# Issuing queue for the small norm-weight vector loads at kernel start

A Trainium2 kernel in raw Bass, reviewed for correctness before it was run.

## The reference

~~~python
import jax, jax.numpy as jnp
from jax import lax
import numpy as np
D_MODEL = 1024
BATCH = 1
SEQ = 256
DEPTH = 1
MEM_LEN = 256
EPS = 1e-6
HG_HEADS = 4
HG_FDIM = 128
HG_IDIM = 128
HG_WIDTH = HG_HEADS * HG_IDIM
GLA_HEADS = 4
GLA_KDIM = 64
GLA_VDIM = 128
GLA_WIDTH = GLA_HEADS * GLA_VDIM
GLA_GATE_RANK = 16
GLA_GATE_NORMALIZER = 16.0
MIX_WIDTH = HG_WIDTH + GLA_WIDTH
CHUNK = 64
IN_SPLITS = (HG_HEADS * HG_FDIM,
             HG_HEADS * HG_FDIM,
             HG_WIDTH,
             HG_WIDTH,
             GLA_HEADS * GLA_KDIM,
             GLA_HEADS * GLA_KDIM,
             GLA_WIDTH,
             GLA_WIDTH,
             GLA_GATE_RANK)
IN_WIDTH = sum(IN_SPLITS)
XA_HEADS = 4
XA_HDIM = D_MODEL // XA_HEADS
N_EXPERTS = 32
TOP_K = 4
D_EXPERT = D_MODEL
SWIGLU_LIMIT = 7.0
SWIGLU_ALPHA = 1.702
MOE_BLOCK = 256
kernel_name = "hybrid_hgrn2_gla_xattn_moe"
def rmsnorm(x, w):
    xf = x.astype(jnp.float32)
    y = xf * lax.rsqrt(jnp.mean(xf * xf, axis=-1, keepdims=True) + EPS)
    return (y * w.astype(jnp.float32)).astype(x.dtype)
def split_heads(a, n):
    b, t, _ = a.shape
    return a.reshape(b, t, n, -1).transpose(0, 2, 1, 3)
def chunked_gated_recurrence(q, k, v, g, scale):
    B, H, T, K = q.shape
    V = v.shape[-1]
    n = T // CHUNK
    def to_chunks(a):
        return a.reshape(B, H, n, CHUNK, a.shape[-1]).transpose(2, 0, 1, 3, 4)
    qc, kc, vc = to_chunks(q * scale), to_chunks(k), to_chunks(v)
    gc = to_chunks(g.astype(jnp.float32))
    causal = jnp.tril(jnp.ones((CHUNK, CHUNK), dtype=bool))[:, :, None]
    def step(S, inp):
        qb, kb, vb, gb = inp
        b = jnp.cumsum(gb, axis=2)
        diff = b[:, :, :, None, :] - b[:, :, None, :, :]
        decay = jnp.exp(jnp.where(causal, diff, -jnp.inf))
        scores = jnp.einsum('bhik,bhjk,bhijk->bhij', qb, kb, decay)
        o = (jnp.einsum('bhij,bhjv->bhiv', scores, vb)
             + jnp.einsum('bhik,bhkv->bhiv', qb * jnp.exp(b), S))
        b_last = b[:, :, -1:, :]
        S_new = (jnp.exp(b_last[:, :, 0, :])[..., None] * S
                 + jnp.einsum('bhjk,bhjv->bhkv', kb * jnp.exp(b_last - b), vb))
        return S_new, o
    S0 = jnp.zeros((B, H, K, V), jnp.float32)
    _, o = lax.scan(step, S0, (qc, kc, vc, gc))
    return o.transpose(1, 2, 0, 3, 4).reshape(B, H, T, V).astype(v.dtype)
def gated_head_norm(o, gate, w):
    b, h, t, vd = o.shape
    o = rmsnorm(o.transpose(0, 2, 1, 3), w)
    return (o * jax.nn.silu(gate.reshape(b, t, h, vd))).reshape(b, t, h * vd)
def token_mix(h, w_in, lb, hg_onorm_w, gla_w_gk2, gla_b_gk, gla_onorm_w, w_out):
    f32 = jnp.float32
    proj = h @ w_in
    idx = np.cumsum(IN_SPLITS)[:-1].tolist()
    (hq, hf, hi, hgate, gq, gk_, gv, ggate, glr) = jnp.split(proj, idx, axis=-1)
    f = lb + (1.0 - lb) * jax.nn.sigmoid(hf.astype(f32))
    hk = (1.0 - f).astype(h.dtype)
    hlogf = jnp.log(f)
    o_hg = chunked_gated_recurrence(split_heads(jax.nn.silu(hq), HG_HEADS),
                                    split_heads(hk, HG_HEADS),
                                    split_heads(hi, HG_HEADS),
                                    split_heads(hlogf, HG_HEADS), 1.0)
    y_hg = gated_head_norm(o_hg, hgate, hg_onorm_w)
    gdecay = jax.nn.log_sigmoid((glr @ gla_w_gk2 + gla_b_gk).astype(f32)) / GLA_GATE_NORMALIZER
    o_gla = chunked_gated_recurrence(split_heads(gq, GLA_HEADS),
                                     split_heads(gk_, GLA_HEADS),
                                     split_heads(gv, GLA_HEADS),
                                     split_heads(gdecay, GLA_HEADS), GLA_KDIM ** -0.5)
    y_gla = gated_head_norm(o_gla, ggate, gla_onorm_w)
    return jnp.concatenate([y_hg, y_gla], axis=-1) @ w_out
def cross_attend(h, m, w_xq, w_xkv, w_xo):
    b, t, d = h.shape
    q = (h @ w_xq).reshape(b, t, XA_HEADS, XA_HDIM)
    k, v = jnp.split(m @ w_xkv, 2, axis=-1)
    k = k.reshape(b, -1, XA_HEADS, XA_HDIM)
    v = v.reshape(b, -1, XA_HEADS, XA_HDIM)
    s = jnp.einsum('bthd,bmhd->bhtm', q, k).astype(jnp.float32) * (XA_HDIM ** -0.5)
    p = jax.nn.softmax(s, axis=-1).astype(v.dtype)
    o = jnp.einsum('bhtm,bmhd->bthd', p, v).reshape(b, t, d)
    return o @ w_xo
def moe(h, w_router, b_router, w_gate_up, b_gate_up, w_down, b_down):
    b, t, d = h.shape
    n_tok = b * t
    h2 = h.reshape(n_tok, d)
    logits = (h2 @ w_router + b_router).astype(jnp.float32)
    top_v, top_i = lax.top_k(logits, TOP_K)
    gates = jax.nn.softmax(top_v, axis=-1).astype(h.dtype)
    n_assign = n_tok * TOP_K
    flat_e = top_i.reshape(-1).astype(jnp.int32)
    flat_tok = jnp.arange(n_assign, dtype=jnp.int32) // TOP_K
    flat_g = gates.reshape(-1)
    order = jnp.argsort(flat_e, stable=True)
    se, stok, sg = flat_e[order], flat_tok[order], flat_g[order]
    counts = jnp.bincount(flat_e, length=N_EXPERTS).astype(jnp.int32)
    starts = jnp.cumsum(counts) - counts
    padded = (counts + MOE_BLOCK - 1) // MOE_BLOCK * MOE_BLOCK
    pends = jnp.cumsum(padded)
    pstarts = pends - padded
    dest = pstarts[se] + (jnp.arange(n_assign, dtype=jnp.int32) - starts[se])
    n_rows = -(-n_assign // MOE_BLOCK) * MOE_BLOCK + N_EXPERTS * MOE_BLOCK
    n_blocks = n_rows // MOE_BLOCK
    row_tok = jnp.zeros((n_rows,), jnp.int32).at[dest].set(stok)
    row_g = jnp.zeros((n_rows,), h.dtype).at[dest].set(sg)
    block_starts = jnp.arange(n_blocks, dtype=jnp.int32) * MOE_BLOCK
    block_e = jnp.clip(jnp.searchsorted(pends, block_starts, side='right'), 0, N_EXPERTS - 1)
    def expert_block(args):
        xb, e = args
        gu = xb @ w_gate_up[e] + b_gate_up[e]
        gate, up = gu[:, :D_EXPERT], gu[:, D_EXPERT:]
        gate = jnp.minimum(gate, SWIGLU_LIMIT)
        up = jnp.clip(up, -SWIGLU_LIMIT, SWIGLU_LIMIT)
        act = (up + 1.0) * gate * jax.nn.sigmoid(SWIGLU_ALPHA * gate)
        return act @ w_down[e] + b_down[e]
    xb = h2[row_tok].reshape(n_blocks, MOE_BLOCK, d)
    yb = lax.map(expert_block, (xb, block_e)).reshape(n_rows, d)
    y = jnp.zeros_like(h2).at[row_tok].add(yb * row_g[:, None])
    return y.reshape(b, t, d)
def setup_inputs(seed: int = 0) -> dict:
    key = jax.random.key(seed)
    ks = jax.random.split(key, 24)
    f32 = jnp.float32
    nrm = lambda k, shape, scale: jax.random.normal(k, shape, f32) * scale
    gain = lambda k, shape: 1.0 + 0.05 * jax.random.normal(k, shape, f32)
    L, D, E, F = DEPTH, D_MODEL, N_EXPERTS, D_EXPERT
    return {
        "x": nrm(ks[0], (BATCH, SEQ, D), 1.0),
        "mem": nrm(ks[1], (BATCH, MEM_LEN, D), 1.0),
        "norm_mix_w": gain(ks[2], (L, D)),
        "w_in": nrm(ks[3], (L, D, IN_WIDTH), D ** -0.5),
        "hg_lb_logits": nrm(ks[4], (L + 1, HG_HEADS * HG_FDIM), 0.1),
        "hg_onorm_w": gain(ks[5], (L, HG_IDIM)),
        "gla_w_gk2": nrm(ks[6], (L, GLA_GATE_RANK, GLA_HEADS * GLA_KDIM), GLA_GATE_RANK ** -0.5),
        "gla_b_gk": nrm(ks[7], (L, GLA_HEADS * GLA_KDIM), 0.1),
        "gla_onorm_w": gain(ks[8], (L, GLA_VDIM)),
        "w_out": nrm(ks[9], (L, MIX_WIDTH, D), MIX_WIDTH ** -0.5),
        "norm_xa_w": gain(ks[10], (L, D)),
        "norm_mem_w": gain(ks[11], (L, D)),
        "w_xq": nrm(ks[12], (L, D, D), D ** -0.5),
        "w_xkv": nrm(ks[13], (L, D, 2 * D), D ** -0.5),
        "w_xo": nrm(ks[14], (L, D, D), D ** -0.5),
        "norm_moe_w": gain(ks[15], (L, D)),
        "w_router": nrm(ks[16], (L, D, E), D ** -0.5),
        "b_router": nrm(ks[17], (L, E), 0.01),
        "w_gate_up": nrm(ks[18], (L, E, D, 2 * F), D ** -0.5),
        "b_gate_up": nrm(ks[19], (L, E, 2 * F), 0.01),
        "w_down": nrm(ks[20], (L, E, F, D), F ** -0.5),
        "b_down": nrm(ks[21], (L, E, D), 0.01),
        "norm_final_w": gain(ks[22], (D,)),
    }
def reference(x, mem, norm_mix_w, w_in, hg_lb_logits, hg_onorm_w, gla_w_gk2, gla_b_gk,
              gla_onorm_w, w_out, norm_xa_w, norm_mem_w, w_xq, w_xkv, w_xo, norm_moe_w,
              w_router, b_router, w_gate_up, b_gate_up, w_down, b_down, norm_final_w):
    lbs = jnp.cumsum(jax.nn.softmax(hg_lb_logits.astype(jnp.float32), axis=0), axis=0)
    for l in range(DEPTH):
        h = rmsnorm(x, norm_mix_w[l])
        x = x + token_mix(h, w_in[l], lbs[l], hg_onorm_w[l], gla_w_gk2[l], gla_b_gk[l],
                          gla_onorm_w[l], w_out[l])
        x = x + cross_attend(rmsnorm(x, norm_xa_w[l]), rmsnorm(mem, norm_mem_w[l]),
                             w_xq[l], w_xkv[l], w_xo[l])
        x = x + moe(rmsnorm(x, norm_moe_w[l]), w_router[l], b_router[l], w_gate_up[l],
                    b_gate_up[l], w_down[l], b_down[l])
    return rmsnorm(x, norm_final_w)
_drawn_inputs = setup_inputs
def setup_inputs(seed=0):
    import zlib
    import numpy as np
    out = dict(_drawn_inputs(seed))
    spreads = {}
    factors = {'hg_lb_logits': 3.645,
     'norm_xa_w': 8.0,
     'b_gate_up': 8.0,
     'b_down': 8.0,
     'b_router': 3.085}
    for name, (base, spread) in spreads.items():
        noise = np.random.default_rng([zlib.crc32(name.encode()), seed]).standard_normal(out[name].shape)
        drawn = base * np.exp(spread * noise) if base else spread * noise
        out[name] = __import__('jax').numpy.asarray(drawn.astype(out[name].dtype))
    for name, factor in factors.items():
        out[name] = (out[name] * factor).astype(out[name].dtype)
    return out
~~~

## The kernel before

This version passed the check below.

Parts that the change does not touch are left out, as marked.

~~~python
from contextlib import ExitStack
import numpy as np
import concourse.bass as bass
from concourse import mybir
F32 = mybir.dt.float32
BF16 = mybir.dt.bfloat16
I32 = mybir.dt.int32
U32 = mybir.dt.uint32
ALU = mybir.AluOpType
ACT = mybir.ActivationFunctionType
AX = mybir.AxisListType
P = 128
D = 1024
T = 256
NT = T // P
KT = D // P
EPS = 1e-6
CHUNK = 64
VD = 128
HEADS = 4
QT = 6
GKD = 64
RANK = 16
GATE_NORM = 16.0
C_HQ, C_HF, C_HI, C_HG, C_GQ, C_GV, C_GG, C_GLR = 0, 512, 1024, 1536, 2048, 2560, 3072, 3584
XH = 4
E = 32
TOPK = 4
LIMIT = 7.0
ALPHA = 1.702
ROWS = 64
MAXB = T // ROWS
CHUNKS = 12
GU_CHUNKS = KT
TWOFOLD = GU_CHUNKS + 1
WARM_UP = 12
LAST_PAIRS = 4
BIAS_PARTS = (0, 2 * E, 3 * E)
PW = 512
SLOTS = 6
PANELS = [("w_in", C_HF, "hf1"), ("w_in", C_HQ, "hq1"), ("w_in", C_GQ, "gk"), ("w_in", C_HI, "hi1"),
# ... lines 42 to 44 left out
LEVELS = [1, 2, 4, 8, 16, 32, 64, 128]
# ... lines 46 to 49 left out
JOBS = (four("xT") + ["hf0", "hf1", "glr", "z"] + four("mT") + ["hq0", "hq1", "fT0", "fT1", "b0", "b1", "b2", "gq", "gk"]
# ... lines 51 to 56 left out
SEMS = """w_mix_in mem_in vec_in lb_in glr_in gk_bias_in router_in moe_row_in final_row_in down_bias_in gu_bias_in
# ... lines 58 to 61 left out
 g_clamped u_clamped sig_ready act_ready selg_ready chunk_used actT_psum actT_ready yb_ready
 scattered seeded out_squared out_ready stored""".split()
def build(nc, A, out):
    ctx = ExitStack()
    with ctx:
        ctx.enter_context(nc.allow_non_contiguous_dma("small vectors are laid out by feature"))
        def sb(name, cols, dt=F32, rows=P):
            return ctx.enter_context(nc.sbuf_tensor(name, [rows, cols], dt))
        sem = {n: ctx.enter_context(nc.semaphore(n)) for n in SEMS}
        bank_full = [ctx.enter_context(nc.semaphore(f"bank_full{b}")) for b in range(8)]
        bank_taken = [ctx.enter_context(nc.semaphore(f"bank_taken{b}")) for b in range(8)]
        x_in = [ctx.enter_context(nc.semaphore(f"x_in{t}")) for t in range(NT)]
        panel_in = [ctx.enter_context(nc.semaphore(f"panel_in{s}")) for s in range(SLOTS)]
        odd_in = [ctx.enter_context(nc.semaphore(f"odd_in{k}")) for k in range(TWOFOLD)]
        chunk_in = [ctx.enter_context(nc.semaphore(f"chunk_in{k}")) for k in range(CHUNKS)]
        banks = [ctx.enter_context(nc.psum_tensor(f"bank{b}", [P, 512], F32)) for b in range(8)]
        ring = sb("ring", CHUNKS * 2048)
        x_res_t = sb("x_res", NT * D)
        region1 = sb("region1", KT * T)
        region2 = sb("region2", KT * T)
        region3_tmp = sb("region3_tmp", KT * T + 1024)
        region3, tmp_t = region3_tmp[:, 0:KT * T], region3_tmp[:, KT * T:]
        region5 = sb("region5", NT * D)
        region6 = sb("region6", NT * D)
        region7 = sb("region7", 3 * QT * T)
        region10 = sb("region10", NT * D)
        r_t = sb("r_levels", 2 * QT * T)
        s_rows = sb("s_rows", 2 * HEADS * 3 * P + 1024)
        s_t, row_t = s_rows[:, 0:2 * HEADS * 3 * P], s_rows[:, 2 * HEADS * 3 * P:]
        ident = sb("ident", P)
        tri = sb("tri", P)
        strict = sb("strict", P)
        ones = sb("ones", P)
        ident3 = sb("ident3", E)
        iota = sb("iota", T)
        onorm = sb("onorm", 2 * VD)
        cols = sb("norm_cols", 4 * KT)
        stat = sb("stat", 96)
        idx8 = sb("idx8", NT * 8, U32)
        table = sb("table", 3 * E + 1, I32, rows=1)
        def fm(t, off=0):
            return t[:, off:off + KT * T].rearrange("p (k t) -> p k t", t=T)
        def tm(t, off=0, n=D):
            return t[:, off:off + NT * n].rearrange("p (t n) -> p t n", n=n)
        x_res = tm(x_res_t)
        hT, yT, aT, oT = fm(region1), fm(region1), fm(region1), fm(region1)
        memT, h2T = fm(region2), fm(region2)
        f_tok = tm(region3, 0, 512)
        zb = tm(region3, 1024, 256)
        ez = tm(region3, 1536, 256)
        xkT = fm(region3)
        b_gu = region3[:, 0:D].bitcast(BF16)
        mem_raw, v_tok = tm(region5), tm(region5)
        probs = region5[:, :].rearrange("p (t h m) -> p t h m", t=NT, h=XH)
        lb2 = region6[:, 0:1024].rearrange("p (a n) -> p a n", a=2)
        gates = tm(region6)
        probsT = region6[:, :].rearrange("p (h m t) -> p h m t", h=XH, m=2)
        qT = region7[:, 0:1536].rearrange("p (k t) -> p k t", t=T)
        kT = region7[:, 1536:3072].rearrange("p (k t) -> p k t", t=T)
        bT = region7[:, 3072:4608].rearrange("p (k t) -> p k t", t=T)
        w_glr = region7[:, 3072:3200].rearrange("p (k n) -> p k n", n=RANK)
        gk2 = region7[0:RANK, 3200:3456]
        glrT = region7[0:RANK, 3456:3712]
        sel = region7[:, 0:NT * ROWS // 2].bitcast(BF16).rearrange("p (t r) -> p t r", t=NT)
        one_hot = region7[:, 64:64 + ROWS // 2].bitcast(BF16)
        selg = region7[:, 128:384].rearrange("p (t r) -> p t r", t=NT)
        combT = region7[:, 384:640]
        xbT, actT = (region7[:, c:c + KT * ROWS].rearrange("p (k r) -> p k r", r=ROWS) for c in (640, 1152))
        act_t, g_t, u_t, sg_t, yb = (region7[:, c:c + 512] for c in range(1664, 4224, 512))
        w_router = region7[:, 1024:1280].rearrange("p (k n) -> p k n", n=E)
        b_router = region7[:, 1280:1280 + E]
        xn, h2 = tm(region10), tm(region10)
        squares = r_t[:, 2 * D:3 * D]
        R = r_t[:, :].rearrange("p (a k t) -> p a k t", a=2, t=T)
        qxT = fm(r_t)
        b_gu_raw = r_t[:, 0:2 * D]
        h2_parts = r_t[:, :].bitcast(BF16).rearrange("p (i t n) -> p i t n", i=3, t=NT)
        o_tok = r_t[:, 0:NT * D].rearrange("p (t n) -> p t n", n=D)
        S = s_t[:, :].rearrange("p (h a i) -> p h a i", h=2 * HEADS, a=3)
        def S_gla(half):
            return S[:, HEADS + half::2, :, :]
        g_tok = tm(s_t, 0, 768)
        sig_f = tm(s_t, 1536, 512)
        l_z = tm(s_t, 2560, 256)
        xv0, xv1 = tm(tmp_t, 0, 512), tm(s_t, 0, 512)
        tmp = tmp_t[:, :].rearrange("p (a n) -> p a n", a=2)
        gk_bias = tmp_t[:, 0:256]
        x_diag, mem_diag = tm(tmp_t, 512, P), tm(tmp_t, 768, P)
        x1_diag, x2_diag = tm(s_t, 2048, P), tm(s_t, 2304, P)
        small = region7[:, 1664:2176]
        odd = [region5[:, :], s_rows[:, 0:2 * D], region6[:, :], region3_tmp[:, D:3 * D], region1[:, :], s_rows[:, 2 * D:4 * D],
               region2[:, :], x_res_t[:, :], region10[:, :]]
        masks = row_t[:, 0:(len(LEVELS) - 1) * P].rearrange("p (l i) -> p l i", i=P)
        norm_row = row_t[:, :]
        w_mix, w_xa, w_mem, w_moe = (cols[:, i * KT:(i + 1) * KT] for i in range(4))
        rstd = stat[:, 0:8]
        ssq = stat[:, 8:16]
        hsq = stat[:, 16:32].rearrange("p (t h) -> p t h", t=NT)
        hrms = stat[:, 64:80].rearrange("p (t h) -> p t h", t=NT)
        newton = stat[:, 80:96].rearrange("p (a n) -> p a n", a=2)
        dots = stat[:, 32:48].rearrange("p (t h) -> p t h", t=NT)
        nmax = stat[:, 48:56].rearrange("p (t h) -> p t h", t=NT)
        psums = stat[:, 56:64].rearrange("p (t h) -> p t h", t=NT)
        logits, chosen, gate_ex = (small[:, c:c + NT * E].rearrange("p (t e) -> p t e", t=NT) for c in range(0, 192, 64))
        gate_tok, rank_m = (region7[:, c:c + NT * E].rearrange("p (t e) -> p t e", t=NT) for c in (4224, 4288))
        top8, idxf = (small[:, c:c + NT * 8].rearrange("p (t e) -> p t e", t=NT) for c in (320, 336))
        gsum, ngmax, nb_col = small[:, 352:354], small[:, 354:356], small[0:E, 356:357]
        table_f = small[0:1, 360:360 + 3 * E]
        def panel(n):
            s = n % SLOTS
            return ring[:, s * 4096:(s + 1) * 4096].rearrange("p (k n) -> p k n", n=PW)
        def chunk(k):
            return ring[:, k * 2048:(k + 1) * 2048]
        def bank_of(job):
            return banks[JOBS.index(job) % 8]
        def wait_full(eng, job):
            n = JOBS.index(job)
            eng.wait_ge(bank_full[n % 8], n // 8 + 1)
        def wait_taken(eng, job):
            n = JOBS.index(job)
            eng.wait_ge(bank_taken[n % 8], n // 8 + 1)
        def taken(ins, job):
            ins.then_inc(bank_taken[JOBS.index(job) % 8], 1)
        bank_y = [[bank_of("eT10"), bank_of("router0")], [bank_of("eT11"), bank_of("router1")]]
        bank_a, bank_g, bank_u, bank_d = (bank_of(job) for job in ("rank", "count", "table", "gT"))
        block = ctx.enter_context(nc.Block())
        def by_feature(v):
            return v.rearrange("(k p) -> p k", p=P)
        @block.sync
        def _(sp):
            for t in range(NT):
                sp.dma_start(x_res[:, t, :], A["x"][0, t * P:(t + 1) * P, :]).then_inc(x_in[t], 16)
            sp.dma_start(w_mix, by_feature(A["norm_mix_w"][0])).then_inc(sem["w_mix_in"], 16)
            weight = {"w_in": A["w_in"], "w_xkv": A["w_xkv"], "w_out": A["w_out"], "w_xq": A["w_xq"], "w_xo": A["w_xo"]}
            for n, (name, c0, _) in enumerate(PANELS):
                if n >= SLOTS:
                    wait_full(sp, PANELS[n - SLOTS][2])
                src = weight[name][0, :, c0:c0 + PW].rearrange("(k p) n -> p k n", p=P)
                sp.dma_start(panel(n), src).then_inc(panel_in[n % SLOTS], 16)
                if n == 0:
                    sp.dma_start(lb2, A["hg_lb_logits"].rearrange("(o a) n -> o a n", o=1).broadcast_to([P, 2, 512])).then_inc(sem["lb_in"], 16)
                    sp.dma_start(w_glr, A["w_in"][0, :, C_GLR:C_GLR + RANK].rearrange("(k p) n -> p k n", p=P)).then_inc(sem["glr_in"], 16)
                    sp.dma_start(gk2, A["gla_w_gk2"][0]).then_inc(sem["glr_in"], 16)
                    sp.dma_start(gk_bias, A["gla_b_gk"].broadcast_to([P, 256])).then_inc(sem["gk_bias_in"], 16)
                    sp.dma_start(mem_raw, A["mem"][0].rearrange("(t p) n -> p t n", p=P)).then_inc(sem["mem_in"], 16)
            def load_chunk(e, k, odd_e=False):
                dst, signal = (odd[k], odd_in[k]) if odd_e and k < TWOFOLD else (chunk(k), chunk_in[k])
                if k < GU_CHUNKS:
                    src = A["w_gate_up"][0, e, k * P:(k + 1) * P, :]
                else:
                    j = k - GU_CHUNKS
                    src = A["w_down"][0, e, 2 * j * P:(2 * j + 2) * P, :].rearrange("(a p) n -> p a n", p=P)
                    dst = dst.rearrange("p (a n) -> p a n", a=2)
                sp.dma_start(dst, src).then_inc(signal, 16)
            slots = {PANELS[n][2]: n % SLOTS for n in range(len(PANELS) - SLOTS, len(PANELS))}
            places = {"pT3": [0], "pv3": [1, 2, 3], "xo11": [4], "eT11": [5], "router1": [6]}
            for job in JOBS:
                if job in slots or job in places:
                    wait_full(sp, job)
                if job in slots:
                    load_chunk(0, 2 * slots[job])
                    load_chunk(0, 2 * slots[job] + 1)
                if job == "eT11":
                    sp.wait_ge(sem["h2_ready"], NT)
                for k in places.get(job, []):
                    load_chunk(1, k, True)
            sp.wait_ge(sem["seeded"], 2 * NT)
            load_chunk(1, 7, True)
            sp.wait_ge(sem["part_ready"], 3 * NT)
            load_chunk(1, 8, True)
            wait_taken(sp, "table")
            def refill(e, chunks, odd_e, ahead):
                used = sp.value_load(table[0:1, bass.ds(e + 2 * E + 1, 1)], min_val=0, max_val=CHUNKS * MAXB * E)
                for k in chunks:
                    sp.wait_ge(sem["chunk_used"], used + (k + 1))
                    load_chunk(e + ahead, k, odd_e)
            twofold, single = range(TWOFOLD), range(TWOFOLD, CHUNKS)
            with sp.Fori(0, E // 2 - 1 - LAST_PAIRS) as i:
                for parity in range(2):
                    e = sp.snap(2 * i + parity)
                    refill(e, twofold, parity == 1, 2)
                    refill(e, single, False, 1)
            with sp.Fori(E // 2 - 1 - LAST_PAIRS, E // 2 - 1) as i:
                for parity in range(2):
                    e = sp.snap(2 * i + parity)
                    refill(e, single, False, 1)
                    refill(e, twofold, parity == 1, 2)
            refill(E - 2, single, False, 1)
            total = sp.value_load(table[0:1, 3 * E:3 * E + 1], min_val=E, max_val=MAXB * E)
            sp.wait_ge(sem["chunk_used"], sp.snap(total * CHUNKS))
            sp.dma_start(norm_row, A["norm_final_w"].rearrange("(o n) -> o n", o=1).broadcast_to([P, D])).then_inc(sem["final_row_in"], 16)
            for t in range(NT):
                for h in range(2):
                    sp.wait_ge(sem["out_ready"], 2 * t + h + 1)
                    sp.dma_start(out[0, t * P:(t + 1) * P, h * 512:(h + 1) * 512],
                                 xn[:, t, h * 512:(h + 1) * 512]).then_inc(sem["stored"], 16)
            sp.wait_ge(sem["stored"], 16 * 2 * NT)
        @block.gpsimd
        def _(pool):
            steps = [0]
            def link(ins):
                steps[0] += 1
                ins.then_inc(sem["pool_step"], 1)
                pool.wait_ge(sem["pool_step"], steps[0])
            link(pool.memset(ident[:, :], 0.0))
            pool.affine_select(out=ident[:, :], in_=ident[:, :], compare_op=ALU.not_equal, fill=1.0, base=0,
                               pattern=[[-1, P]], channel_multiplier=1).then_inc(sem["ident_ready"], 1)
            link(pool.memset(ones[:, :], 1.0))
            link(pool.affine_select(out=tri[:, :], in_=ones[:, :], compare_op=ALU.is_ge, fill=0.0, base=0,
                                    pattern=[[1, P]], channel_multiplier=-1))
            link(pool.memset(tri[0:CHUNK, CHUNK:P], 0.0))
            link(pool.affine_select(out=strict[:, :], in_=ones[:, :], compare_op=ALU.is_gt, fill=0.0, base=0,
                                    pattern=[[1, P]], channel_multiplier=-1))
            link(pool.memset(ident3[:, :], 0.0))
            for first in BIAS_PARTS:
                link(pool.affine_select(out=ident3[:, :], in_=ident3[:, :], compare_op=ALU.not_equal, fill=1.0, base=-first,
                                        pattern=[[-1, E]], channel_multiplier=1))
            pool.iota(iota[:, :], pattern=[[1, T]], base=0, channel_multiplier=0,
                      allow_small_or_imprecise_dtypes=True).then_inc(sem["consts_ready"], 1)
            pool.dma_start(w_mem, by_feature(A["norm_mem_w"][0])).then_inc(sem["vec_in"], 16)
            pool.dma_start(w_moe, by_feature(A["norm_moe_w"][0])).then_inc(sem["vec_in"], 16)
            pool.dma_start(w_xa, by_feature(A["norm_xa_w"][0])).then_inc(sem["vec_in"], 16)
            pool.dma_start(onorm[:, 0:VD], A["hg_onorm_w"].broadcast_to([P, VD])).then_inc(sem["vec_in"], 16)
            pool.dma_start(onorm[:, VD:2 * VD], A["gla_onorm_w"].broadcast_to([P, VD])).then_inc(sem["vec_in"], 16)
            for n, s in enumerate(LEVELS[:-1]):
                m = masks[:, n, :].rearrange("p (b a r) -> p b a r", a=2, r=s)
                link(pool.memset(masks[:, n, :], 0.0))
                link(pool.memset(m[:, :, 1, :], 1.0))
                link(pool.affine_select(out=m[:, :, 1, :], in_=m[:, :, 1, :], compare_op=ALU.is_ge, fill=0.0, base=0,
                                        pattern=[[-2 * s, P // (2 * s)], [0, s]], channel_multiplier=1))
                pool.affine_select(out=m[:, :, 1, :], in_=m[:, :, 1, :], compare_op=ALU.is_gt, fill=0.0, base=s,
                                   pattern=[[2 * s, P // (2 * s)], [0, s]], channel_multiplier=-1).then_inc(sem["masks_ready"], 1)
            for job in ("b0", "b1", "b2"):
                wait_full(pool, job)
            pool.memset(s_t[:, :], 0.0).then_inc(sem["s_zeroed"], 1)
            wait_full(pool, "diag")
            pool.dma_start(w_router, A["w_router"][0].rearrange("(k p) n -> p k n", p=P)).then_inc(sem["router_in"], 16)
            pool.dma_start(b_router, A["b_router"].broadcast_to([P, E])).then_inc(sem["router_in"], 16)
            for job in level_jobs(64):
                wait_taken(pool, job)
            pool.dma_start(norm_row, A["norm_moe_w"].broadcast_to([P, D])).then_inc(sem["moe_row_in"], 16)
            pool.memset(yb, 0.0).then_inc(sem["yb_ready"], 1)
            pool.wait_ge(sem["yb_ready"], 1)
            for half in range(2):
                pool.dma_start(yb[half * ROWS:half * ROWS + E, :],
                               A["b_down"][0, :, half * 512:(half + 1) * 512]).then_inc(sem["down_bias_in"], 16)
            wait_full(pool, "sc11")
            for first in BIAS_PARTS:
                pool.dma_start(b_gu_raw[first:first + E, :], A["b_gate_up"][0]).then_inc(sem["gu_bias_in"], 16)
            pool.memset(b_gu[E:2 * E, :], 0.0).then_inc(sem["gu_bias_zeroed"], 1)
            pool.wait_ge(sem["gu_bias_zeroed"], 1)
            for i in range(2):
                for t in range(NT):
                    pool.wait_ge(sem["part_ready"], i * NT + t + 1)
                    pool.tensor_tensor(h2[:, t, :], h2[:, t, :], h2_parts[:, i, t], ALU.subtract).then_inc(sem["rest_ready"], 1)
        @block.tensor
        def _(pe):
            begun, done = [0], [0]
            def begin(job):
                n = begun[0]
                begun[0] += 1
                assert JOBS[n] == job, (JOBS[n], job)
                if n >= 8:
                    wait_taken(pe, JOBS[n - 8])
                return banks[n % 8]
            def end(ins):
                ins.then_inc(bank_full[done[0] % 8], 1)
                done[0] += 1
            def arrived(first_job_weight, c0):
                n = [p[:2] for p in PANELS].index((first_job_weight, c0))
                pe.wait_ge(panel_in[n % SLOTS], 16 * (n // SLOTS + 1))
                return panel(n)
            def transposes(prefix, t, src, rhs):
                for h in range(2):
                    bk = begin(f"{prefix}{t}{h}")
                    for i in range(4):
                        k = 4 * h + i
                        last = pe.matmul(bk[:, i * P:(i + 1) * P], src[:, t, k * P:(k + 1) * P], rhs, start=True, stop=True)
                    end(last)
            def normed_transposes(prefix, src, diag, ready):
                for t in range(NT):
                    pe.wait_ge(ready, t + 1)
                    transposes(prefix, t, src, diag[:, t, :])
            def await_rows(needs, k):
                for job in needs.get(k, []):
                    wait_taken(pe, job)
            def by_feature(job, w, m, rhs, needs={}):
                bk = begin(job)
                for i in range(2):
                    for k in range(KT):
                        if i == 0:
                            await_rows(needs, k)
                        last = pe.matmul(bk[:, i * T:(i + 1) * T], w[:, k, (m + i) * P:(m + i + 1) * P], rhs[:, k, :],
                                         start=(k == 0), stop=(k == KT - 1))
                end(last)
            def by_token(job, w, t, lhs, needs={}):
                bk = begin(job)
                for k in range(KT):
                    await_rows(needs, k)
                    last = pe.matmul(bk[:, :], lhs[:, k, t * P:(t + 1) * P], w[:, k, :], start=(k == 0), stop=(k == KT - 1))
                end(last)
            def level(n):
                pe.wait_ge(sem["r_ready"], n + 1)
                s = LEVELS[n]
                tiles = [(t, t) for t in range(NT)] if s < P else [(0, 1)]
                def scores(out_, rows, j, i):
                    return pe.matmul(out_, rows[:, j * P:(j + 1) * P], rows[:, i * P:(i + 1) * P], start=True, stop=True)
                for j, i in tiles:
                    bk = begin(f"lv{s}_h{j}")
                    for h in range(HEADS):
                        last = scores(bk[:, h * P:(h + 1) * P], R[:, n % 2, h, :], j, i)
                    end(last)
                pair_banks = [begin(f"lv{s}_g{half}") for half in range(2)]
                for h in range(2):
                    for a, (j, i) in enumerate(tiles):
                        c = (h * len(tiles) + a) * P
                        last = [scores(pair_banks[half][:, c:c + P], R[GKD * half:GKD * (half + 1), n % 2, HEADS + h, :], j, i)
                                for half in range(2)]
                for half in range(2):
                    end(last[half])
            pe.wait_ge(sem["ident_ready"], 1)
            for n in range(WARM_UP):
                pe.matmul(banks[7][:, 0:P], ident[:, :], ident[:, :], start=(n == 0), stop=(n == WARM_UP - 1))
            pe.wait_ge(sem["consts_ready"], 1)
            normed_transposes("xT", x_res, x_diag, sem["x_diag"])
            w = arrived("w_in", C_HF)
            by_token("hf0", w, 0, hT, {0: ["xT00"], 4: ["xT01"]})
            by_token("hf1", w, 1, hT, {0: ["xT10"], 4: ["xT11"]})
            pe.wait_ge(sem["glr_in"], 32)
            bk = begin("glr")
            for k in range(KT):
                last = pe.matmul(bk[0:RANK, 0:T], w_glr[:, k, :], hT[:, k, :], start=(k == 0), stop=(k == KT - 1))
            end(last)
            wait_taken(pe, "glr")
            bk = begin("z")
            for t in range(NT):
                last = pe.matmul(bk[:, t * 256:(t + 1) * 256], glrT[:, t * P:(t + 1) * P], gk2, start=True, stop=True)
            end(last)
            normed_transposes("mT", mem_raw, mem_diag, sem["mem_diag"])
            w = arrived("w_in", C_HQ)
            by_feature("hq0", w, 0, hT)
            by_feature("hq1", w, 2, hT)
            pe.wait_ge(sem["f_ready"], NT)
            for i in range(2):
                bk = begin(f"fT{i}")
                for a in range(2):
                    for t in range(NT):
                        last = pe.transpose(bk[:, a * T + t * P:a * T + (t + 1) * P],
                                            f_tok[:, t, (2 * i + a) * P:(2 * i + a + 1) * P], ident[:, :])
                end(last)
            pe.wait_ge(sem["lnf_ready"], NT)
            pe.wait_ge(sem["g_ready"], 1)
            for i in range(3):
                bk = begin(f"b{i}")
                for a in range(2):
                    for t in range(NT):
                        last = pe.matmul(bk[:, a * T + t * P:a * T + (t + 1) * P],
                                         g_tok[:, t, (2 * i + a) * P:(2 * i + a + 1) * P], tri[:, :], start=True, stop=True)
                end(last)
            w = arrived("w_in", C_GQ)
            by_feature("gq", w, 0, hT)
            by_feature("gk", w, 2, hT)
            for n, (name, c0) in enumerate((("hi", C_HI), ("gv", C_GV), ("hg", C_HG), ("gg", C_GG))):
                w = arrived("w_in", c0)
                by_token(f"{name}0", w, 0, hT)
                by_token(f"{name}1", w, 1, hT)
                level(n)
            for job in four("mT"):
                wait_taken(pe, job)
            w = arrived("w_xkv", 0)
            by_feature("xk0", w, 0, memT)
            by_feature("xk1", w, 2, memT)
            level(4)
            by_feature("xk2", arrived("w_xkv", PW), 0, memT)
            level(5)
            level(6)
# ... lines 438 to 453 left out
            for t in range(NT):
                for g, group in enumerate("hg"):
                    bk = begin(f"o{t}{group}")
                    for h in range(HEADS):
                        hh = g * HEADS + h
                        parts = [(0, 0)] if t == 0 else [(2, 0), (1, 1)]
                        for a, j in parts:
                            last = pe.matmul(bk[:, h * VD:(h + 1) * VD], S[:, hh, a, :], v_tok[:, j, hh * VD:(hh + 1) * VD],
                                             start=(j == 0), stop=(j == t))
                    end(last)
# ... lines 464 to 474 left out
            mix(1, 1)
            by_feature("xk3", arrived("w_xkv", PW), 2, memT)
            normed_transposes("aT", x_res, x1_diag, sem["x1_diag"])
            for i in range(2):
                w = arrived("w_xq", i * PW)
                by_feature(f"xq{2 * i}", w, 0, aT, {0: ["aT00", "aT10"], 4: ["aT01", "aT11"]})
                by_feature(f"xq{2 * i + 1}", w, 2, aT)
            for h in range(2):
                for job in (f"xk{2 * h}", f"xk{2 * h + 1}", f"xq{2 * h}", f"xq{2 * h + 1}"):
# ... lines 484 to 775 left out
        def _(dve):
# ... lines 777 to 802 left out
            def weigh_tile(prefix, t, dst, w):
                for h in range(2):
                    job = f"{prefix}{t}{h}"
                    wait_full(dve, job)
                    taken(v.tensor_tensor(dst[:, 4 * h:4 * h + 4, t * P:(t + 1) * P], tiles(job, P),
                                          w[:, 4 * h:4 * h + 4].unsqueeze(2).broadcast_to([P, 4, P]), ALU.mult), job)
            def weigh(prefix, dst, w):
                for t in range(NT):
# ... lines 811 to 827 left out
            wait_full(dve, "z")
            ins = v.tensor_tensor(zb, tiles("z", 256), gk_bias.unsqueeze(1).broadcast_to([P, NT, 256]), ALU.add)
            taken(ins, "z")
            wait_taken(dve, "z")
            v.scalar_tensor_tensor(ez, zb, -1.0, zb, ALU.mult, ALU.min).then_inc(sem["z_abs"], 1)
            dve.wait_ge(sem["vec_in"], 80)
            weigh("mT", memT, w_mem)
            dve.wait_ge(sem["z_ln"], 1)
            v.scalar_tensor_tensor(g_tok[:, :, 512:768], zb, 0.0, l_z, ALU.min, ALU.subtract).then_inc(sem["g_ready"], 1)
# ... lines 837 to 848 left out
            def differences(n):
# ... lines 850 to 854 left out
                if s < CHUNK:
                    b1, b2 = halves(bT, s)
                    r1, r2 = halves(Rn, s)
                    last = b1[:, :, s - 1:s].broadcast_to(list(b1.shape))
                    v.tensor_tensor(r1, last, b1, ALU.subtract)
                    v.tensor_tensor(r2, b2, last, ALU.subtract).then_inc(sem["r_diff"], 1)
# ... lines 861 to 863 left out
                def end_of(c):
                    return ends[:, :, c, :].broadcast_to([P, QT, CHUNK])
                if s == CHUNK:
                    for c in (0, 2):
# ... lines 868 to 884 left out
            def take_scores(n):
                s = LEVELS[n]
                mask = masks[:, n, :].bitcast(I32)
                for t in range(NT):
                    job = f"lv{s}_h{t}"
                    wait_full(dve, job)
                    taken(v.copy_predicated(S[:, 0:HEADS, t, :], mask.unsqueeze(1).broadcast_to([P, HEADS, P]), tiles(job, P)), job)
                for half in range(2):
                    job = f"lv{s}_g{half}"
                    wait_full(dve, job)
                    src = bank_of(job)[:, :].rearrange("p (h t i) -> p h t i", h=2, t=NT)
                    taken(v.copy_predicated(S_gla(half)[:, :, 0:NT, :],
                                            mask.unsqueeze(1).unsqueeze(1).broadcast_to([P, 2, NT, P]), src), job)
            def gate(name, g):
                for t in range(NT):
# ... lines 900 to 903 left out
                    wait_taken(dve, job)
                    d4 = dst.rearrange("p (h n) -> p h n", n=VD)
                    v.tensor_tensor(d4, d4, onorm[:, g * VD:(g + 1) * VD].unsqueeze(1).broadcast_to([P, HEADS, VD]),
                                    ALU.mult).then_inc(sem["gate_ready"], 1)
            for job in ("b0", "b1", "b2"):
# ... lines 909 to 926 left out
            for t in range(NT):
                for g, group in enumerate("hg"):
                    job = f"o{t}{group}"
                    wait_full(dve, job)
                    for h in range(HEADS):
                        hh = g * HEADS + h
                        ins = v.scalar_tensor_tensor(o_tok[:, t, hh * VD:(hh + 1) * VD], v_tok[:, t, hh * VD:(hh + 1) * VD],
                                                     dots[:, t, hh:hh + 1], bank_of(job)[:, h * VD:(h + 1) * VD], ALU.mult, ALU.add)
                    taken(ins, job)
                    wait_taken(dve, job)
                ot = o_tok[:, t, :]
                o8 = ot.rearrange("p (h n) -> p h n", n=VD)
                link(v.tensor_tensor(xn[:, t, :], ot, ot, ALU.mult))
                link(v.tensor_reduce(hsq[:, t, :], xn[:, t, :].rearrange("p (h n) -> p h n", n=VD), AX.X, ALU.add))
                inv_rms(hrms[:, t, :], hsq[:, t, :], VD)
                link(v.tensor_tensor(o8, o8, hrms[:, t, :].unsqueeze(2).broadcast_to([P, 2 * HEADS, VD]), ALU.mult))
                v.tensor_tensor(ot, ot, gates[:, t, :], ALU.mult).then_inc(sem["y_ready"], 1)
            def add_rows(prefix, t):
# ... lines 945 to 949 left out
            for t in range(NT):
                add_rows("out", t)
                norm_diag(t, 4, sem["x1_squared"], x1_diag, sem["x1_diag"])
            weigh("aT", aT, w_xa)
            for h in range(2):
                for t in range(NT):
# ... lines 956 to 958 left out
            for h in range(2):
                for t in range(NT):
# ... lines 961 to 963 left out
                    p2 = probs[:, t, 2 * h:2 * h + 2, :]
                    v.tensor_tensor(p2, p2, r.unsqueeze(2).broadcast_to([P, 2, T]), ALU.mult).then_inc(sem["p_ready"], 1)
            def experts_input(t):
                v.scalar_tensor_tensor(h2[:, t, :], x_res[:, t, :], rstd[:, 6 + t:7 + t], norm_row, ALU.mult,
# ... lines 968 to 993 left out
            add_rows("xo", 1)
            weigh_tile("eT", 0, h2T, w_moe)
            norm_diag(1, 6, sem["x2_squared"], x2_diag, sem["x2_diag"])
            experts_input(1)
            weigh_tile("eT", 1, h2T, w_moe)
            v.memset(selg[:, :, :], 0.0)
            dve.wait_ge(sem["router_in"], 32)
# ... lines 1001 to 1006 left out
            link(v.reciprocal(gsum, gsum))
            link(v.tensor_tensor(gate_tok, gate_tok, gsum.unsqueeze(2).broadcast_to([P, NT, E]), ALU.mult))
            v.tensor_copy(selg[:, :, :].rearrange("p t (h r) -> p t h r", h=2)[:, :, :, 0:E],
                          gate_tok.unsqueeze(2).broadcast_to([P, NT, 2, E])).then_inc(sem["gates_ready"], 1)
            wait_full(dve, "count")
            count = bank_of("count")[0:E, 0:1]
# ... lines 1013 to 1032 left out
            with dve.Fori(0, E) as e:
                blocks = dve.value_load(table[0:1, bass.ds(e, 1)], min_val=1, max_val=MAXB)
                with dve.Fori(0, blocks) as c:
                    rows = iota[:, bass.ds(c * ROWS, ROWS)]
                    v.tensor_copy(one_hot, ident3[:, bass.ds(e, 1)].broadcast_to([P, ROWS]))
                    for t in range(NT):
                        ins = v.tensor_scalar(sel[:, t, :], rows, rank_m[:, t, bass.ds(e, 1)], None, ALU.is_equal)
# ... lines 1040 to 1065 left out
_INS = ["x", "mem", "norm_mix_w", "w_in", "hg_lb_logits", "hg_onorm_w", "gla_w_gk2", "gla_b_gk", "gla_onorm_w", "w_out",
        "norm_xa_w", "norm_mem_w", "w_xq", "w_xkv", "w_xo", "norm_moe_w", "w_router", "b_router", "w_gate_up",
        "b_gate_up", "w_down", "b_down", "norm_final_w"]
def kernel(**inputs):
# ... lines 1070 to 1073 left out
    for name in _INS:
        a = np.ascontiguousarray(inputs[name])
        arrays[f"in_{name}"] = a
        aps[name] = nc.dram_tensor(f"in_{name}", a.shape, mybir.dt.from_np(a.dtype), kind="ExternalInput").ap()
    out = nc.dram_tensor("out_0", (1, T, D), F32, kind="ExternalOutput").ap()
# ... lines 1079 to 1082 left out
~~~

## The change

The five small loads (three norm weights laid out by feature and two head-norm rows broadcast over the partitions) move from the Pool queue to the SP queue. There they follow the first weight panel and the other small inputs. SP's hardware descriptor generation starts a transfer sooner than Pool's software path. Pool is then free to go straight from its constants to building the level masks.

~~~diff
--- before.py
+++ after.py
@@ -203,8 +203,13 @@
                     sp.dma_start(w_glr, A["w_in"][0, :, C_GLR:C_GLR + RANK].rearrange("(k p) n -> p k n", p=P)).then_inc(sem["glr_in"], 16)
                     sp.dma_start(gk2, A["gla_w_gk2"][0]).then_inc(sem["glr_in"], 16)
                     sp.dma_start(gk_bias, A["gla_b_gk"].broadcast_to([P, 256])).then_inc(sem["gk_bias_in"], 16)
                     sp.dma_start(mem_raw, A["mem"][0].rearrange("(t p) n -> p t n", p=P)).then_inc(sem["mem_in"], 16)
+                    sp.dma_start(w_mem, by_feature(A["norm_mem_w"][0])).then_inc(sem["vec_in"], 16)
+                    sp.dma_start(w_moe, by_feature(A["norm_moe_w"][0])).then_inc(sem["vec_in"], 16)
+                    sp.dma_start(w_xa, by_feature(A["norm_xa_w"][0])).then_inc(sem["vec_in"], 16)
+                    sp.dma_start(onorm[:, 0:VD], A["hg_onorm_w"].broadcast_to([P, VD])).then_inc(sem["vec_in"], 16)
+                    sp.dma_start(onorm[:, VD:2 * VD], A["gla_onorm_w"].broadcast_to([P, VD])).then_inc(sem["vec_in"], 16)
             def load_chunk(e, k, odd_e=False):
                 dst, signal = (odd[k], odd_in[k]) if odd_e and k < TWOFOLD else (chunk(k), chunk_in[k])
                 if k < GU_CHUNKS:
                     src = A["w_gate_up"][0, e, k * P:(k + 1) * P, :]
@@ -277,13 +282,8 @@
                 link(pool.affine_select(out=ident3[:, :], in_=ident3[:, :], compare_op=ALU.not_equal, fill=1.0, base=-first,
                                         pattern=[[-1, E]], channel_multiplier=1))
             pool.iota(iota[:, :], pattern=[[1, T]], base=0, channel_multiplier=0,
                       allow_small_or_imprecise_dtypes=True).then_inc(sem["consts_ready"], 1)
-            pool.dma_start(w_mem, by_feature(A["norm_mem_w"][0])).then_inc(sem["vec_in"], 16)
-            pool.dma_start(w_moe, by_feature(A["norm_moe_w"][0])).then_inc(sem["vec_in"], 16)
-            pool.dma_start(w_xa, by_feature(A["norm_xa_w"][0])).then_inc(sem["vec_in"], 16)
-            pool.dma_start(onorm[:, 0:VD], A["hg_onorm_w"].broadcast_to([P, VD])).then_inc(sem["vec_in"], 16)
-            pool.dma_start(onorm[:, VD:2 * VD], A["gla_onorm_w"].broadcast_to([P, VD])).then_inc(sem["vec_in"], 16)
             for n, s in enumerate(LEVELS[:-1]):
                 m = masks[:, n, :].rearrange("p (b a r) -> p b a r", a=2, r=s)
                 link(pool.memset(masks[:, n, :], 0.0))
                 link(pool.memset(m[:, :, 1, :], 1.0))
~~~

## The check

The check is the build for the chip, then a run in the instruction-level simulator with its race detector on. The run must end, and the outputs must be finite and agree with the reference within bounds. The ways it can end:

A. it passes
B. a data race: two accesses to the same memory (SBUF, PSUM or DRAM) that nothing orders, a PSUM bank conflict among them
C. a semaphore race: a wait that different increments can meet, or an increment or clear that is not ordered with a wait and can change what the wait sees
D. deadlock or hang: instructions wait on each other for ever, whether the build finds the cycle, the simulator stops, or the run times out
E. NaN or inf turns up in an output or on the way
F. wrong values: finite, but they differ from the reference by more than the check allows
G. a read of memory that was never written or still holds another tile's data, or an access out of bounds
H. the build refuses the kernel: no space, an operand or instruction that the hardware rules do not allow, or a check of the builder such as low-precision accumulation
I. the chip stops the program with an error

## The review, before the run

**The semaphore.** `vec_in` gets five increments of 16 before the change and five after it, all inside `if n == 0:`, which is taken once. The visible wait is `dve.wait_ge(sem["vec_in"], 80)`, and 5 × 16 = 80. It can be met only when all five loads have landed, so their order of completion does not matter. All five increments now come from one queue, as before. No Pool increment of `vec_in` remains in the code shown.

**Destinations.** `w_mem`, `w_moe` and `w_xa` are columns 16:24, 24:32 and 8:16 of the dedicated tensor `cols`. `w_mix` takes 0:8 under its own semaphore. The two `onorm` halves are 0:128 and 128:256 of a dedicated tensor. Neither tensor shares bytes with a region that is reused, so the loads need no wait at their new position. The visible readers (`weigh("mT", memT, w_mem)`, `weigh("aT", aT, w_xa)`, the `eT` tiles and `gate`) are all on the Vector engine after the wait for 80.

**Lost transitive order.** This place deserves the least trust.
- Formerly, the Vector engine's wait on `vec_in` also placed it after every linked Pool instruction ahead of those loads: `ident`, `ones`, `tri`, `strict` and `ident3`. That edge is gone, so each constant needs another path.
- The iota increments `consts_ready` on its own completion, after every `link` before it has been waited on. `ident`'s unlinked select increments `ident_ready`.
- The Tensor engine waits on both semaphores before its first `xT` transposes. The Vector engine waits on Tensor banks: `wait_full(dve, "z")` stands just ahead of the old edge.
- So later Vector reads of `iota` and `ident3` in the expert loop stay ordered through Tensor. Building `x_diag` from `ident` comes before the `vec_in` wait and cannot have leaned on it.
- The masks were issued after the five loads, so `vec_in` never covered them. They signal `masks_ready`, which is unchanged.

**Pool after the removal.** Pool never waited on the five loads, so the mask loop had no ordering from them. It only starts earlier. `masks` lies in `row_t`, columns 3072:3968 of `s_rows`. The early users `g_tok`, `sig_f` and `l_z` end at column 3072, so nothing visible collides. The memset of `s_t` still waits for banks `b0`, `b1` and `b2`.

**SP progress.** The new loads come before the first `n >= SLOTS` wait, and the additions wait on nothing. Panels 1 to 5 are issued slightly later, which cannot form a cycle. Panel slots and `panel_in` counts are unchanged.

**Legality on the SP queue.**
- All five are plain fp32 copies with no cast or accumulate, so hardware descriptor generation is allowed.
- `by_feature(A["norm_mix_w"][0])` already runs on SP with the identical [128, 8] strided pattern. Each such load has 1024 four-byte elements over 16 engines, about 64 descriptors each. That is far below the 65,535 limit given in the Trainium skill's "DMA: Bandwidth & Descriptors".
- The broadcast form matches the existing `gk_bias` load on SP.
- The block-level `by_feature` is the one in scope. The Tensor function's redefinition is local to that function.

**Numerics.** Sources, shapes, dtypes and destinations are the same, so the values are the same.

**Residual doubt.** A Scalar-engine use of `vec_in` in the omitted lines could have relied on Pool's constants through it. The Tensor waits cover any consumer that follows a bank.

Chances: A 95%, B 2%, C 1%, D 0.5%, E 0.2%, F 0.5%, G 0.3%, H 0.4%, I 0.1%.

Forecast: A.

## The result

The version passed the check.

## Which parts matter

Each of these was run through the same check:

- the change without its part at lines 207 to 207 (from `def load_chunk(e, k, odd_e=False):`) of the kernel before: deadlocked ("DeadlockException: Deadlock detected! / simulate(): machine quiescent with 17 timeline(s) still parked — deadlock: /   core 0 I-2175: parked on SemWait { wait: SyncWait { sync_type: semaphore, id: 173, ant_name: Some("bank_full0"), wait_mode: sem_ge_imm, wait_value: Some(3), wait_reg: None }, receive_overhead_ns: 8 }")
- the change without its part at lines 281 to 285 (from `pool.dma_start(w_mem, by_feature(A["norm_mem_w"][0])).then_inc(sem["ve`) of the kernel before: failed with a data race ("RaceCondition: Single-core race (core 0) / WRITE(norm_cols) without proper synchronization with prior op WRITE(norm_cols) that updates vec_in to 16, but this WRITE only waited on vec_in >= 0. Both are SDMA packets (numbered per (queue, engine) ring, over the whole run, in the order their producers registered them): prior is packets on SWDGE queue 0 (qPoolDynamic) engines 0,1,2,3,4,5,6,7,8,9,10,11,12,13,14,15 (#0 on engine 0); current is packets on HWDGE queue of SP (qSPDynamicHW) engines 0,1,2,3,4,5,6,7,8,9,10,11,12,13,14,15 (#9 on engine 0): different D")

## Why

**The semaphore total is kept.** The Vector engine waits once in the printed code, with `dve.wait_ge(sem["vec_in"], 80)`. The new SP loads give 5 × 16 = 80, inside `if n == 0:`, which is taken in one trip of the panel loop. The sum can be reached only when all five loads are complete, so their order of landing does not matter.

**The SP half is needed.** With the added SP loads left out, nothing shown raises `vec_in`, and the run deadlocked.
- In code order, the Vector engine reaches the wait for 80 after `wait_taken(dve, "z")` and the `z_abs` step. It comes before `weigh("mT", memT, w_mem)` and before the instruction that increments `g_ready`.
- The Tensor engine has `pe.wait_ge(sem["g_ready"], 1)` directly before the loop that begins `b0`, `b1` and `b2`.
- Pool has `wait_full(pool, job)` for those three jobs, directly before its memset of `s_t`.
- So Vector holds up Tensor, and Tensor holds up Pool.

The reported wait fits this. Counting `JOBS` gives four `xT`, then `hf0`, `hf1`, `glr`, `z`, four `mT`, `hq0`, `hq1`, `fT0`, `fT1`. Job `b0` is therefore number 16, on bank 0 with target 16 // 8 + 1 = 3, which is `bank_full0` at 3. Pool's wait matches, though the message names no engine and omitted lines may hold another such wait. The parked wait is a consequence; the missing increments are the cause.

**The Pool half must go.** With the old Pool loads kept beside the new ones, the detector reported WRITE(norm_cols) against WRITE(norm_cols), a SWDGE packet of Pool against a HWDGE packet of SP. Both queues then write the same `cols` bytes and nothing orders them. The message gives the first Pool packet (#0 on engine 0), and `w_mem` is Pool's first visible load. `w_mem` is also the tenth visible SP load, which agrees with #9 if each load makes one packet per engine. Doubled increments would also let 80 be met by a mixture of the two sets; the run stopped at the race and did not show this.

**Destinations are free.** `cols` and `onorm` are tensors of their own. `w_mix` uses `cols` 0:8; the moved loads use 8:16, 16:24 and 24:32. With the move complete, each range has one visible writer, and the position in the SP stream needs no wait.

**The lost Pool order is replaced.** The old wait on `vec_in` also put the Vector engine after Pool's linked constant instructions; the iota is not linked. `ident_ready` and `consts_ready` still signal the constants. Tensor waits on both before the `xT` jobs, and Vector waits on `z`, a later Tensor job, just ahead of the `vec_in` wait.

**Slips that would have mattered.** Placing the loads in the panel loop but outside `if n == 0:` would repeat them for every panel, so later copies would rewrite the vectors with nothing shown to order them against the reads (not run). Lowering the wait below 80 would let it pass before every vector had landed (not run).

**Not settled.** No run measures whether the move saves time. The pass and the absence of a race report cover the omitted Scalar-engine and Vector-engine lines in this run; the printed code alone does not.

## On a chip

No time for either version is shown, so a chip run must tell whether moving the loads helps. The Trainium skill's "DMA: Bandwidth & Descriptors" gives HWDGE an earlier first byte than SWDGE, but says that all issuing engines share the same 16 DMA engines, so the five loads still compete with the weight panels queued near them.

## The review in hindsight

The forecast of A was right. The step that decided it was the pairing of count and ownership: five increments of 16 against the wait for 80, with "No Pool increment of `vec_in` remains in the code shown". The two runs with a part left out break exactly these two facts. Without the SP loads the total cannot be reached, and with both sets `norm_cols` has two unordered writers.

The review also looked beyond the semaphore. It found that the old wait carried an order after Pool's constants, and it followed the replacement through `consts_ready`, the Tensor engine and `wait_full(dve, "z")`. The pass agrees with that path, though no run removed a link of it.

One small inexactness: the list of "linked" instructions includes `ident`, while only its memset is linked and its select signals `ident_ready`, as the review says itself in the next bullet. Nothing in the forecast rests on it.

## What to carry to other kernels

When loads move from one queue to another, check the move as a pair. Leaving out the new issue starved the wait and deadlocked, and leaving in the old issue made two queues write the same bytes without order.
Recount the shared semaphore against its full total.
In a deadlock report, convert the parked bank and value back to a job and walk upstream. Here the wait on `bank_full0` was a consequence of a load semaphore that nothing in the printed code raised.
